# A change to a kernel

A Trainium2 kernel in raw Bass. Each change is traced through the code before it is run; then its result is given, and at the end why.

## The inputs

From the reference program:

~~~python
D_MODEL = 2048
BATCH = 1
SEQ = 256
DEPTH = 2
DEC_BATCH = 1
DEC_SEQ = 64
PAST_LEN = 512
CHUNK = 64
QBLOCK = 128
HEAD_DIM = 64
MIX_WIDTH = D_MODEL
GROUP_WIDTH = MIX_WIDTH // 4
A_HEADS = GROUP_WIDTH // HEAD_DIM
A_KV_HEADS = 2
A_WINDOW = 128
A_WIN_CHUNKS = A_WINDOW // CHUNK
B_HEADS = 4
B_QK_DIM = 64
B_V_DIM = GROUP_WIDTH // B_HEADS
C_HEADS = 8
C_Q_RANK = 384
C_KV_RANK = 128
C_NOPE = 64
C_ROPE = 32
C_V_DIM = GROUP_WIDTH // C_HEADS
ROPE_THETA = 10000.0
D_HEADS = 8
D_HEAD_DIM = GROUP_WIDTH // D_HEADS
D_FF = 4 * D_MODEL
PLE_DIM = 256
NORM_EPS = 1e-6
NEG = -1e30
IN_SPLITS = (A_HEADS * HEAD_DIM, A_KV_HEADS * HEAD_DIM, A_KV_HEADS * HEAD_DIM,
             B_HEADS * 2 * B_QK_DIM, B_HEADS * 2 * B_QK_DIM, B_HEADS * B_V_DIM,
             C_Q_RANK, C_KV_RANK, C_ROPE,
             D_HEADS * D_HEAD_DIM, D_HEADS * D_HEAD_DIM, D_HEADS * D_HEAD_DIM, D_HEADS)
IN_WIDTH = sum(IN_SPLITS)
kernel_name = 'hybrid_stream_encoder_step'
~~~

The reference program's inputs, by name, type and shape:

~~~text
x_prompt: float32 [1, 256, 2048]
x_sample: float32 [1, 64, 2048]
p_prompt: float32 [2, 1, 256, 256]
p_sample: float32 [2, 1, 64, 256]
cache_a_k: float32 [2, 1, 128, 2, 64]
cache_a_v: float32 [2, 1, 128, 2, 64]
cache_b_k: float32 [2, 1, 512, 4, 2, 64]
cache_b_v: float32 [2, 1, 512, 4, 128]
cache_c_kv: float32 [2, 1, 512, 128]
cache_c_krope: float32 [2, 1, 512, 32]
cache_d_k: float32 [2, 1, 512, 8, 64]
cache_d_v: float32 [2, 1, 512, 8, 64]
cache_d_logf: float32 [2, 1, 512, 8]
g_mix: float32 [2, 2048]
w_in: float32 [2, 2048, 4392]
a_gq: float32 [2, 64]
a_gk: float32 [2, 64]
a_sinks: float32 [2, 8]
b_gq: float32 [2, 64]
b_gk: float32 [2, 64]
b_lq1: float32 [2, 64]
b_lk1: float32 [2, 64]
b_lq2: float32 [2, 64]
b_lk2: float32 [2, 64]
b_gout: float32 [2, 128]
c_gcq: float32 [2, 384]
c_wq_up: float32 [2, 384, 768]
c_gckv: float32 [2, 128]
c_wkv_up: float32 [2, 128, 1024]
c_gqn: float32 [2, 64]
c_gkn: float32 [2, 64]
c_gqr: float32 [2, 32]
c_gkr: float32 [2, 32]
d_gq: float32 [2, 64]
d_gk: float32 [2, 64]
d_bf: float32 [2, 8]
w_out: float32 [2, 2048, 2048]
g_mlp: float32 [2, 2048]
w_up: float32 [2, 2048, 8192]
w_down: float32 [2, 8192, 2048]
g_ple: float32 [2, 2048]
w_ple: float32 [2, 256, 2048]
w_ple_gate: float32 [2, 2048, 2048]
~~~

## The kernel

This version passes the check below. Parts that the changes do not touch are left out, as marked.

~~~python
import concourse.bass as bass
from concourse import mybir
from contextlib import ExitStack
DM, SEQ, DSEQ, PAST, DEPTH = 2048, 256, 64, 512, 2
TOK = SEQ + DSEQ
CHUNK, WINDOW = 64, 128
HD = 64
ROPE, CQR, CKVR = 32, 384, 128
FF, PLE = 8192, 256
EPS = 1e-6
NEG = -1e30
KB = DM // 128
UK = 2
RING = 4
# ... lines 15 to 24 left out
VOFF, _n = {}, 0
for _name, _w in VECS:
# ... lines 27 to 29 left out
GROUPS = "AABBCCDD"
MAPS = 4
# ... lines 32 to 36 left out
def build(nc, I, O):
# ... lines 38 to 41 left out
    with ctx:
        f32r = mybir.dt.float32r
        top = [nc.sbuf_base + (-nc.sbuf_base) % 64]
        def sb(name, shape, dtype=f32, at=None):
            words = 1
            for n in shape[1:]:
                words *= n
            if at is None:
                at = top[0]
                top[0] += 4 * (words + (-words) % 8)
            return nc.alloc_sbuf_tensor_at(name, shape, dtype, offset=at)
        def sem(name):
            return ctx.enter_context(nc.semaphore(name))
        x = sb("x", [128, KB, TOK])
        at = top[0]
        xg = sb("xg", [128, KB * TOK + 64])
        xhi = sb("xhi", [128, KB, TOK], f32r, at)
        at = top[0]
        hid = sb("hid", [128, KB, TOK])
        hhi = sb("hhi", [128, KB, TOK], f32r, at)
        ring = sb("ring", [128, RING, 1024])
# ... lines 63 to 67 left out
        arena = sb("arena", [128, KB * TOK])
        proj_bd = arena[:, 0:3 * 1536].rearrange("p (t n) -> p t n", t=3)
        plout = arena[:, :].rearrange("p (b n) -> p b n", b=KB)
# ... lines 71 to 88 left out
        at = top[0]
        proj_ac = sb("proj_ac", [128, 3, 768], at=at)
# ... lines 91 to 105 left out
        end, top[0] = top[0], region
        cqT_pad = cqT[:, 3 * TOK:]
        whi = sb("whi", [128, RING, 1024], f32r)
# ... lines 109 to 115 stand in the diff
        ps = ctx.enter_context(nc.psum_tensor("ps", [128, 8, 512], f32))
        psf = ps[:, :, :].rearrange("p b n -> p (b n)")
        ident = table[:, T_ID:T_ID + 128]
# ... lines 119 to 124 left out
            w = dict(VECS)[name]
            return vec[:, VOFF[name]:VOFF[name] + w]
        raw_loaded = [sem(f"raw_loaded{i}") for i in range(RING)]
# ... lines 128 to 133 stand in the diff
        hi_ready = sem("hi_ready")
        lo_ready = sem("lo_ready")
        acc_ready = sem("acc_ready")
# ... lines 137 to 142 left out
        proj_copied = sem("proj_copied")
# ... lines 144 to 186 left out
        pad_cleared = sem("pad_cleared")
        cleared = sem("cleared")
        pe_passed = sem("pe_passed")
# ... lines 190 to 196 stand in the diff
        N_RMS = 2 + FG
        SLOPE_A = [2.0 ** -(h + 1) for h in range(8)]
        SLOPE_B = [2.0 ** -(2 * (h + 1)) for h in range(4)]
        WIN = {"A": [(0, 8, 2, 512, 0), (1, 4, 4, 256, 512)],
               "B": [(2, 8, 2, 512, 0), (3, 8, 2, 512, 512), (4, 8, 2, 512, 1024)],
               "C": [(5, 8, 2, 512, 0), (6, 2, 16, 40, 512)],
               "D": [(7, 8, 2, 512, 0), (8, 8, 2, 512, 512), (9, 8, 2, 512, 1024)]}
        CHUNK_AT = {c[0]: c for cs in WIN.values() for c in cs}
# ... lines 205 to 223 stand in the diff
                    AT[_j, _place], _todo = _todo[:_n], _todo[_n:]
# ... lines 225 to 232 stand in the diff
        N_NORM = len(NORM)
        PREP = {}
        for j, g in enumerate(GROUPS):
# ... lines 236 to 247 left out
        KEXTENT = {"A": HD, "B": HD, "C": CEXT, "D": DEXT}
# ... lines 249 to 263 left out
        def kdT(j):
            return kT[0:KEXTENT[GROUPS[j]], :, :]
# ... lines 266 to 273 left out
        def query_src(j, m, t):
            g, hh = GROUPS[j], j % 2
# ... lines 276 to 278 left out
        def new_key_src(j, m, t):
            g, hh = GROUPS[j], j % 2
            if g == "A":
                return proj(g)[:, t, 512 + hh * HD:512 + (hh + 1) * HD]
            if g == "B":
                return proj(g)[:, t, 512 + hh * 256 + m * HD:512 + hh * 256 + (m + 1) * HD]
            return kext_of(g)[:, (5, 6, 4)[t], m, :]
        def cached_key_src(j, m, t):
            g = GROUPS[j]
            return kcache[:, t, m * HD:(m + 1) * HD] if g in "AB" else kext_of(g)[:, t, m, :]
        def values(j, col, w, t):
            g, hh = GROUPS[j], j % 2
# ... lines 291 to 299 left out
        def _(sp):
            def load(l, q4, u, dst_cols, src, tail=False):
                s = u % RING
                if tail:
                    sp.wait_ge(lo_ready, l * TAIL + 4 * q4 + u + 1 - TAIL0 - RING)
                else:
                    sp.wait_ge(unit_used, l * UNITS + 4 * q4 + u + 1)
                dst = ring[:, s, 0:dst_cols]
# ... lines 308 to 318 stand in the diff
            sp.dma_start(arena[0:DSEQ, 0:DM], I["x_sample"][0, :, :]).then_inc(x_loaded, 16)
            with sp.Fori(0, DEPTH) as l:
                for i, (no, u) in enumerate(STREAM):
                    if no == "lat":
                        hh, part = u // 3, u % 3
                        c0 = hh * 384 + part * 192
                        src = (I["c_wq_up"][l, :, c0:c0 + 192].rearrange("(a p) n -> p a n", p=128) if part < 2
# ... lines 326 to 331 stand in the diff
                    if ncol == 40:
# ... lines 333 to 351 stand in the diff
                             hid[:, :, :].rearrange("p a b -> p (a b)")[:, tile * DM:(tile + 1) * DM]).then_inc(x_loaded, 16)
            sp.wait_ge(y_copied, 12)
            sp.dma_start(O["y_sample"][0, :, :], arena[0:DSEQ, 0:DM]).then_inc(x_loaded, 16)
            sp.wait_ge(x_loaded, 96)
# ... lines 356 to 358 left out
        def _(pool):
            def hold(s, value):
                pool.wait_ge(s, value)
                pool.sem_inc(pool_passed, 1)
            pool.dma_start(table[:, :], I["table"]).then_inc(table_loaded, 16)
            pool.sem_inc(proj_free, 1)
            for t, val in ((ones[:, :], 1.0), (eps[:, :], EPS), (xg[:, KB * TOK:], 0.0),
# ... lines 366 to 368 left out
            with pool.Fori(0, DEPTH) as l:
                hold(job_out, l * 8 + 1)
                with nc.allow_non_contiguous_dma("feature-major gains"):
                    pool.dma_start(gains[:, 0, :], I["g_mix"][l, :].rearrange("(a p) -> p a", p=128)).then_inc(mix_loaded, 16)
                hold(half_free, l * CHUNKS + 2)
                nc.gpsimd.memset(cqT_pad, 0.0).then_inc(pad_cleared, 1)
                for name, w in VECS:
                    src = I[name][l, :] if name != "lam_init" else I["lam_init"][l, :]
                    pool.dma_start(vec[:, VOFF[name]:VOFF[name] + w], src.partition_broadcast(128)).then_inc(vec_loaded, 16)
                with nc.allow_non_contiguous_dma("feature-major gains"):
                    for i, name in enumerate(("g_mlp", "g_ple")):
                        pool.dma_start(gains[:, 1 + i, :], I[name][l, :].rearrange("(a p) -> p a", p=128)).then_inc(vec_loaded, 16)
                pool.dma_start(flog[:, 0:4, :], I["cache_d_logf"][l, 0, :, :].rearrange("(t p) h -> p t h", p=128))\
                    .then_inc(fc_loaded, 16)
                def loads(j):
                    g, hh = GROUPS[j], j % 2
                    if j:
                        hold(prep_full, l * N_PREP + prep_no(j - 1, len(PREP[j - 1])))
                    if g == "A":
                        pool.dma_start(kcache[:, 3, 0:HD], I["cache_a_k"][l, 0, :, hh, :]).then_inc(kc_loaded, 16)
                    elif g in "BD":
                        src = (I["cache_b_k"][l, 0].rearrange("(t p) h c d -> p t (h c d)", p=128) if g == "B"
                               else I["cache_d_k"][l, 0].rearrange("(t p) h d -> p t (h d)", p=128))
                        pool.dma_start(kcache[:, :, :], src[:, :, hh * 256:(hh + 1) * 256]).then_inc(kc_loaded, 16)
                    elif hh == 0:
                        pool.dma_start(kcache[:, :, 0:CKVR], I["cache_c_kv"][l, 0].rearrange("(t p) d -> p t d", p=128))\
                            .then_inc(kc_loaded, 16)
                        pool.dma_start(kcache[:, :, CKVR:CKVR + ROPE],
                                       I["cache_c_krope"][l, 0].rearrange("(t p) d -> p t d", p=128)).then_inc(kc_loaded, 16)
                    hold(job_out, l * 8 + j + 1)
                    if g == "A":
                        pool.dma_start(vtok[:, 3, 0:HD], I["cache_a_v"][l, 0, :, hh, :]).then_inc(vc_loaded, 16)
# ... lines 401 to 445 left out
                pool.dma_start(otmp[:, 0:2, :], I["p_prompt"][l, 0].rearrange("(t p) n -> p t n", p=128)).then_inc(ple_loaded, 16)
                pool.dma_start(otmp[0:DSEQ, 2, :], I["p_sample"][l, 0]).then_inc(ple_loaded, 16)
                with pool.Fori(0, TAIL // RING) as u4:
                    for s in range(RING):
                        hold(hi_ready, l * TAIL + RING * u4 + s + 1)
                        nc.gpsimd.tensor_tensor(wlo[:, s, :], ring[:, s, :], whi[:, s, :].bitcast(f32), ALU.subtract)\
# ... lines 452 to 457 left out
        def _(pe):
            mm = nc.tensor.matmul
            def hold(s, value):
                pe.wait_ge(s, value)
                pe.sem_inc(pe_passed, 1)
            def unit(l, n):
                hold(raw_loaded[n % RING], 16 * (l * SLOT + n // RING + 1))
                return ring[:, n % RING, :]
            def tail_unit(l, q4, u):
                hold(lo_ready, l * TAIL + 4 * q4 + u + 1 - TAIL0)
                return [w[:, u % RING, :].rearrange("p (a n) -> p a n", a=UK) for w in (whi, wlo)]
            def product(out, w, k, m, x2, start, stop):
                (hi, lo), (xh, xl), cols = w, x2, slice(m * 128, (m + 1) * 128)
# ... lines 471 to 481 stand in the diff
                        if m == 3 and u == 0 and before_last:
                            before_last()
                        for k in range(nk):
                            last = product(ps[:, 4 * half + m, 0:TOK], w, k, m, src(u * nk + k),
                                           u == 0 and k == 0, u == units - 1 and k == nk - 1)
                        if u == units - 1 and m < 3:
                            last.then_inc(bank_full, 1)
                    last.then_inc(unit_used, 1)
            def x_block(k):
                return xhi[:, k, :], xlo[:, k, :]
            def hid_block(k):
                return hhi[:, k, :], hlo[:, k, :]
            def rms_feature(l, p, half):
                hold(acc_ready, l * 3 + p + 1)
# ... lines 496 to 502 stand in the diff
                    if no == 0:
                        hold(gained, l * KB + min(KB, (u + 1) * nk + 1))
                w, out = ring[:, POS[no, u] % RING, :], ps[:, chunk_bank(no) + t, :]
                if ncol == 40:
                    n = (ROPE, 8)[u]
                    wv, out, blocks, o = w[:, 0:KB * n].rearrange("p (a n) -> p a n", a=KB), out[:, ROPE * u:ROPE * u + n], KB, 0
                else:
                    wv, out, blocks, o = w[:, 0:nk * ncol].rearrange("p (a n) -> p a n", a=nk), out[:, 0:ncol], KB, u * nk
                for k in range(nk):
                    at = (o + k) * TOK + t * 128
                    last = mm(out, xg[:, at:at + 128], wv[:, k, :], start=(o + k == 0), stop=(o + k == blocks - 1))
                if t == 2:
# ... lines 515 to 523 stand in the diff
                g = GROUPS[j] if j != "lat" else None
                for i, (what, m) in enumerate(PREP[j]):
                    b = i % 4
# ... lines 527 to 544 left out
            def latents(l, j):
# ... lines 546 to 552 left out
                w = [unit(l, POS["lat", 3 * hh + i])[:, 0:576].rearrange("p (a n) -> p a n", a=3) for i in range(2)]
                for t in range(3):
                    for i in range(2):
                        for k in range(3):
                            last = mm(ps[:, t, i * 192:(i + 1) * 192], cqT[:, k * TOK + t * 128:k * TOK + t * 128 + 128],
# ... lines 558 to 560 left out
                    else:
                        last.then_inc(unit_used, 2)
                wk = unit(l, POS["lat", 3 * hh + 2])[:, 0:512]
# ... lines 564 to 574 left out
                last.then_inc(unit_used, 1)
            def score_map(l, q):
# ... lines 577 to 579 left out
                k0, ns = PAST - cached_keys(g), samples(g)
# ... lines 581 to 583 left out
                n0 = min(ns, 512)
# ... lines 585 to 660 left out
            for k in range(KB):
# ... lines 662 to 664 left out
                tr(ps[:, k % 8, 128:256], hflat[:, DM + k * 128:DM + (k + 1) * 128])
                tr(ps[:, k % 8, 256:TOK], arena[0:DSEQ, k * 128:(k + 1) * 128]).then_inc(x_full, 1)
            pe.sem_inc(unit_used, RING)
            with pe.Fori(0, DEPTH) as l:
                hold(half_free, l * CHUNKS + 2)
                for no, u, t in pieces("A"):
                    w_in_piece(l, no, u, t)
                    if (no, u, t) == (0, 7, 2):
                        hold(acc_ready, l * 3 + 1)
                        for tile in range(3):
                            last = mm(ps[:, 3, tile:tile + 1], acc[:, tile * 128:(tile + 1) * 128], ones[:, 0:1],
                                      start=True, stop=True)
                        last.then_inc(rms_summed, 1)
                for j, g in enumerate(GROUPS):
                    if j:
                        hold(hid_copied, l * 16 + 2 * j)
                    if j == 4:
# ... lines 682 to 684 left out
                        prep(l, "lat")
# ... lines 686 to 688 left out
                    if j == 6:
                        hold(flog_ready, l + 1)
                        hold(fc_loaded, 16 * (l + 1))
                        for tiles in ([0, 1, 2, 3, 4], [5, 6]):
                            for n, t in enumerate(tiles):
                                rows = DSEQ if t == 4 else 128
                                for e in tiles[:n]:
                                    mm(ps[:, 0, t * 8:(t + 1) * 8], ones[:, :], flog[:, e, :], start=(e == tiles[0]), stop=False)
                                last = mm(ps[:, 0, t * 8:(t + 1) * 8], tri[0:rows, :], flog[0:rows, t, :], start=(n == 0), stop=True)
                        last.then_inc(fcum_full, 1)
                    fill(l, j, "prep")
                    if g in "AB":
                        hold(kc_loaded, 16 * (l * KC[-1] + KC[j]))
                        hold(group_ready, l * 4 + "ABCD".index(g) + 1)
                    else:
                        hold(ext_ready, l * 4 + j - 3)
# ... lines 705 to 718 stand in the diff
                            rms_feature(l, 1, 1)
                    for c in range(4):
                        gemm_chunk(l, 35 + 16 * g + 2 * c, c % 2, 8 + 8 * g + c, hid_block,
                                   before_unit=(lambda u: hold(hid_ready, l * 64 + g * 16 + 2 * u + 2)) if c == 0 else None)
# ... lines 723 to 729 left out
                for c in range(4):
                    hold(half_free, l * CHUNKS + 36 + c + 1)
                    w = tail_unit(l, 91, c)
                    for m in range(4):
                        for k in range(2):
                            last = product(ps[:, 4 * (c % 2) + m, 0:TOK], w, k, m, (pleh[:, k, :], plel[:, k, :]),
                                           k == 0, k == 1)
# ... lines 737 to 743 stand in the diff
                        rms_feature(l, 2, 1)
            hold(half_free, DEPTH * CHUNKS + 2)
            for i in range(12):
# ... lines 747 to 753 left out
        def norm_views(name):
# ... lines 755 to 757 left out
            if name == "C":
                return [(proj_ac[:, :, a:a + w].rearrange("p t (h d) -> p t h d", d=w), 3, 1, w, 3 * i)
                        for i, (a, w) in enumerate(((0, CQR), (CQR, CKVR), (512, ROPE)))]
# ... lines 761 to 764 left out
        def sq_views(name):
            out, at = [], 0
            for _, t, h, w, _ in norm_views(name):
                out.append(sq[:, at:at + t * h * w].rearrange("p (t h d) -> p t h d", t=t, h=h))
                at += t * h * w
            return out
        def prep_target(j, what, m, b):
# ... lines 772 to 777 left out
            K = KEXTENT[GROUPS[j]]
# ... lines 779 to 782 left out
            k0 = PAST - cached_keys(GROUPS[j])
            return kT[0:K, m, k0:PAST], ps[0:K, b, k0:PAST]
# ... lines 785 to 787 left out
        def _(act):
            A = nc.scalar.activation
# ... lines 790 to 793 left out
            def upper_halves(l, n):
                for s in range(RING):
                    act.wait_ge(raw_loaded[s], 16 * (l * SLOT + n + 1))
                    act.wait_ge(unit_used, l * UNITS + RING * n + s + 1)
                    A(whi[:, s, :], ring[:, s, :], ACT.Copy).then_inc(hi_ready, 1)
# ... lines 799 to 802 left out
            def rms_root(l, n, src, dst):
                act.wait_ge(rms_summed, l * N_RMS + n + 1)
                A(dst, src, ACT.Sqrt, bias=eps[:, 0:1], scale=1.0 / DM).then_inc(rms_ready, 1)
# ... lines 806 to 818 left out
            def prep(l, j):
# ... lines 820 to 839 left out
            def attention(l, j):
# ... lines 841 to 857 left out
                for fb in range(2):
                    act.wait_ge(oT_full, l * 16 + 2 * j + fb + 1)
                    A(hid[:, 2 * j + fb, :], ps[:, 4 - fb, 0:TOK], ACT.Copy).then_inc(hid_copied, 1)
            act.wait_ge(cleared, 1)
            with act.Fori(0, DEPTH) as l:
# ... lines 863 to 865 left out
                act.wait_ge(proj_copied, l * N_WIN + 2)
                norm(l, "A")
                for j, g in enumerate(GROUPS):
                    if j == 2:
                        act.wait_ge(lam_in, l + 1)
                        A(lam[:, 2:4], lam[:, 0:2], ACT.Exp).then_inc(lam_exp, 1)
                        act.wait_ge(proj_copied, l * N_WIN + 5)
                        norm(l, "B")
                    if j == 4:
                        act.wait_ge(proj_copied, l * N_WIN + 7)
# ... lines 876 to 880 left out
                        prep(l, "lat")
                    if g == "C":
                        hh = j - 4
                        for i in range(0, 7, 2):
                            if i < 6:
                                act.wait_ge(lat_full, l * 16 + 8 * hh + 2 + i + 1)
                            else:
                                act.wait_ge(unit_used, l * UNITS + POS["lat", 3 * hh + 2] + 1 + RING)
# ... lines 889 to 895 left out
                    if j == 6:
                        act.wait_ge(proj_copied, l * N_WIN + 10)
# ... lines 898 to 905 stand in the diff
                    rms_root(l, 1 + g, ps[:, 7, 0:TOK], rroot[:, :])
                    with act.Fori(3, 16) as i:
                        upper_halves(l, 27 + 16 * g + i)
                for i in range(9):
                    upper_halves(l, 91 + i)
# ... lines 911 to 917 left out
        def _(dve):
# ... lines 919 to 921 left out
            def done(ins):
                count[0] += 1
                ins.then_inc(step, 1)
                dve.wait_ge(step, here[0] + count[0])
# ... lines 926 to 928 left out
            def add(out, a, b):
                return V.tensor_tensor(out, a, b, ALU.add)
            def squares_pass(l, chunks):
                dve.wait_ge(half_free, l * CHUNKS + 2 + chunks)
                done(mul(hid[:, :, :], x[:, :, :], x[:, :, :]))
                V.tensor_reduce(acc[:, 0:TOK], hid[:, :, :].rearrange("p b t -> p t b"), X, ALU.add).then_inc(acc_ready, 1)
            def gain_split(l, p, chunks):
                dve.wait_ge(half_free, l * CHUNKS + 2 + chunks)
                for b in range(0, KB, 2):
                    for i in range(2):
                        last = V.tensor_scalar(xhi[:, b + i, :], x[:, b + i, :], gains[:, p, b + i:b + i + 1], None, ALU.mult)
                    done(last)
                    for i in range(2):
                        V.scalar_tensor_tensor(out=xlo[:, b + i, :], in0=x[:, b + i, :], scalar=gains[:, p, b + i:b + i + 1],
                                               in1=xhi[:, b + i, :].bitcast(f32), op0=ALU.mult, op1=ALU.subtract)\
                            .then_inc(split_ready, 1)
            def copy_chunk(l, no):
                _, units, nk, ncol, c0 = CHUNK_AT[no]
                g = [g for g in "ABCD" if CHUNK_AT[no] in WIN[g]][0]
                if no == WIN[g][0][0]:
                    dve.wait_ge(proj_free, l * 4 + {"A": 1, "B": 1, "C": 2, "D": 3}[g])
                for t in range(3):
                    if t < 2:
                        dve.wait_ge(proj_full, l * 2 * N_WIN + 2 * no + t + 1)
                    else:
                        dve.wait_ge(unit_used, l * UNITS + POS[no, units - 1] + 1 + RING)
                    if no == 0 and t == 0:
                        dve.wait_ge(rms_ready, l * N_RMS + 1)
                        done(V.reciprocal(rtok[:, :], rroot[:, 0:3]))
                    last = V.tensor_scalar(proj(g)[:, t, c0:c0 + ncol], ps[:, chunk_bank(no) + t, 0:ncol],
                                           rtok[:, t:t + 1], None, ALU.mult)
                last.then_inc(proj_copied, 1)
            def filled(l, j, place):
# ... lines 962 to 967 stand in the diff
                for (_, t, h, w, o), s in zip(norm_views(name), sq_views(name)):
                    last = V.tensor_reduce(ssq[:, o:o + t * h], s, X, ALU.add)
# ... lines 970 to 972 left out
                done(V.reciprocal(rstd[:, 0:tot], root[:, 0:tot]))
# ... lines 974 to 976 left out
                done(last)
# ... lines 978 to 981 left out
            def rope(x1, x2, c, s, a, b):
                mul(a, x2, s)
                done(mul(b, x1, s))
                mul(x1, x1, c)
                done(mul(x2, x2, c))
                V.tensor_tensor(x1, x1, a, ALU.subtract)
                return add(x2, x2, b)
            def prep(l, j):
# ... lines 990 to 994 left out
            def bias_and_max(l, j, maps):
                g, hh = GROUPS[j], j % 2
                for m in maps:
# ... lines 998 to 1000 left out
                    if g in "AB":
                        slope = (SLOPE_A[hh * 4 + m] if g == "A" else SLOPE_B[hh * 2 + m // 2]) / scale_of(g)
                        nd = T_NDA if g == "A" else T_NDB
                        for n, lo, hi, c in ((DSEQ, 0, ns, T_NDS + 576 - ns), (128, 576, 704, nd + 128), (128, 704, 960, nd)):
                            last = V.scalar_tensor_tensor(out=S[0:n, lo:hi], in0=table[0:n, c:c + hi - lo], scalar=slope,
                                                          in1=S[0:n, lo:hi], op0=ALU.mult, op1=ALU.add)
                        done(last)
# ... lines 1008 to 1016 left out
                    if g == "A":
                        sink = v("a_sinks")[:, q:q + 1].broadcast_to([128, 3])
                        done(V.tensor_tensor(mx[:, q, :], mx[:, q, :], sink, ALU.max))
                        V.tensor_tensor(es[:, q, :], sink, mx[:, q, :], ALU.subtract).then_inc(sink_ready, 1)
                    V.tensor_scalar(sm[:, q, :], mx[:, q, :], -scale_of(g), None, ALU.mult).then_inc(shift_ready, 1)
            def attention(l, j):
# ... lines 1023 to 1026 left out
                for i, it in enumerate(its):
# ... lines 1028 to 1032 left out
                    if g == "A":
                        done(add(sums[:, q, :], sums[:, q, :], es[:, q, :]))
                    done(V.reciprocal(rinv[:, q:q + len(maps), :], sums[:, q:q + len(maps), :]))
                    if g == "B":
                        done(V.tensor_scalar(rinv[:, q + 1, :], rinv[:, q + 1, :], lam[:, 5:6], None, ALU.mult))
                        P0, P1 = prob[:, q % 4, :], prob[:, q % 4 + 1, :]
                        spans = ((0, 576, DSEQ), (576, 704, 128), (704, 960, 128))
                        for t, (lo, hi, n) in enumerate(spans):
                            last = V.tensor_scalar(P1[0:n, lo:hi], P1[0:n, lo:hi], rinv[0:n, q + 1, t:t + 1], None, ALU.mult)
                        done(last)
                        for t, (lo, hi, n) in enumerate(spans):
                            last = V.scalar_tensor_tensor(out=P0[0:n, lo:hi], in0=P0[0:n, lo:hi], scalar=rinv[0:n, q, t:t + 1],
                                                          in1=P1[0:n, lo:hi], op0=ALU.mult, op1=ALU.subtract)
# ... lines 1046 to 1056 left out
                    if g == "B":
# ... lines 1058 to 1060 left out
                    if g == "B" or it != its[-1]:
                        last.then_inc(out_copied, 1)
                    else:
                        done(last)
                        V.tensor_copy(otmp[:, 0, 0:1], otok[:, 0, 0:1]).then_inc(out_copied, 1)
                    filled(l, j, f"V{i}")
                if g == "B":
# ... lines 1068 to 1071 left out
                filled(l, j, "out")
            def block_done(l, n0, no, m, units=8):
                if m < 3:
# ... lines 1075 to 1083 stand in the diff
                last.then_inc(half_free, 1)
            V.memset(ps[:, :, :], 0.0).then_inc(x_copied, 1)
            dve.sem_inc(job_out, 1)
            dve.wait_ge(cleared, 1)
            for k in range(KB):
                dve.wait_ge(x_full, k + 1)
                last = V.tensor_copy(x[:, k, :], ps[:, k % 8, 0:TOK])
                if k < KB - 1:
# ... lines 1092 to 1094 left out
            with dve.Fori(0, DEPTH) as l:
# ... lines 1096 to 1104 left out
                done(mul(otmp[:, 0, HD:2 * HD], v("b_lq2"), v("b_lk2")))
                V.tensor_reduce(lam[:, 0:2], otmp[:, 0, 0:2 * HD].rearrange("p (a d) -> p a d", a=2), X, ALU.add)\
# ... lines 1107 to 1110 left out
                for j, g in enumerate(GROUPS):
                    if j == 2:
                        dve.wait_ge(lam_exp, l + 1)
                        done(V.tensor_tensor(lam[:, 4:5], lam[:, 2:3], lam[:, 3:4], ALU.subtract))
                        done(add(lam[:, 5:6], lam[:, 4:5], vec[:, VOFF["lam_init"]:VOFF["lam_init"] + 1]))
                        norm(l, "B")
                        gain(heads("B", 0, 512), v("b_gq"), 3, 8, HD)
                        gain(heads("B", 512, 1024), v("b_gk"), 3, 8, HD).then_inc(group_ready, 1)
                    if j == 4:
# ... lines 1120 to 1122 left out
                        done(mul(proj_ac[:, :, 512:544], proj_ac[:, :, 512:544],
# ... lines 1124 to 1134 left out
                        V.tensor_scalar(d, u, 1.0, 1e-30, ALU.subtract, ALU.add).then_inc(fz_ready, 1)
# ... lines 1136 to 1148 left out
                    if g == "C":
                        hh = j - 4
                        for t in range(3):
                            if t < 2:
                                dve.wait_ge(lat_full, l * 16 + 8 * hh + t + 1)
                            else:
                                dve.wait_ge(unit_used, l * UNITS + POS["lat", 3 * hh + 1] + 1 + RING)
# ... lines 1156 to 1180 left out
                    if j == 6:
                        norm(l, "D")
                        gain(heads("D", 0, 512), v("d_gq"), 3, 8, HD)
                        gain(heads("D", 512, 1024), v("d_gk"), 3, 8, HD).then_inc(group_ready, 1)
                        dve.wait_ge(group_ready, 4 * l + 4)
                        dve.wait_ge(fcum_full, l + 1)
                        done(V.tensor_copy(fcum[:, :, :], ps[:, 0, 0:56].rearrange("p (t h) -> p t h", t=7)))
                    if g == "D":
                        hh = j % 2
                        K, Q = kext_of("D"), qext_of("D")
# ... lines 1191 to 1193 left out
                        sel = slice(hh * 4, hh * 4 + 4)
                        V.tensor_copy(K[:, 0:4, :, 0:HD], kcache[:, :, :].rearrange("p t (m d) -> p t m d", m=MAPS))
                        nk = proj_bd[:, :, 512 + hh * 256:768 + hh * 256].rearrange("p t (m d) -> p t m d", m=MAPS)
                        nq = proj_bd[:, :, hh * 256:(hh + 1) * 256].rearrange("p t (m d) -> p t m d", m=MAPS)
                        V.tensor_copy(K[:, 4:5, :, 0:HD], nk[:, 2:3, :, :])
                        V.tensor_copy(K[:, 5:7, :, 0:HD], nk[:, 0:2, :, :])
# ... lines 1200 to 1205 left out
                            .then_inc(ext_ready, 1)
                    prep(l, j)
                    filled(l, j, "prep")
# ... lines 1209 to 1221 stand in the diff
                with dve.Fori(0, FG) as g:
                    here[0] = l * STEPS + g * UP_STEPS
                    at0 = count[0]
                    dve.wait_ge(rms_ready, l * N_RMS + g + 2)
                    V.reciprocal(rfeat[:, :], rroot[:, :]).then_inc(inv_ready, 1)
                    dve.wait_ge(inv_ready, l * (FG + 1) + g + 1)
                    for c in range(4):
                        for m in range(4):
                            block_done(l, TAIL0 + 32 + 64 * g + 8 * c, 4 + 8 * g + c, m)
                            ins = V.scalar_tensor_tensor(out=t0[:, m % 2, :], in0=ps[:, 4 * (c % 2) + m, 0:TOK], scalar=0.0,
                                                         in1=rfeat[:, :], op0=ALU.max, op1=ALU.mult)
                            if m < 3:
                                done(ins)
                            else:
                                ins.then_inc(half_free, 1)
                                dve.wait_ge(half_free, l * CHUNKS + 2 + 4 + 8 * g + c + 1)
                            mul(hhi[:, 4 * c + m, :], t0[:, m % 2, :], t0[:, m % 2, :])
                            done(mul(t1[:, m % 2, :], t0[:, m % 2, :], t0[:, m % 2, :]))
                            V.tensor_tensor(hlo[:, 4 * c + m, :], t1[:, m % 2, :], hhi[:, 4 * c + m, :].bitcast(f32),
                                            ALU.subtract).then_inc(hid_ready, 1)
                    assert count[0] - at0 == UP_STEPS
                    for c in range(4):
                        add_chunk(l, TAIL0 + 64 + 64 * g + 8 * c, 8 + 8 * g + c, c % 2, 4 * c)
                here[0] = l * STEPS
                count[0] += (FG - 1) * UP_STEPS
                dve.wait_ge(pleT_full, l + 1)
                done(V.tensor_copy(pleh[:, :, :], ps[:, 4:6, 0:TOK]))
                V.tensor_tensor(plel[:, :, :], ps[:, 4:6, 0:TOK], pleh[:, :, :].bitcast(f32), ALU.subtract)\
                    .then_inc(pleT_copied, 1)
                gain_split(l, 2, 4 + 8 * FG)
                for c in range(4):
                    for m in range(4):
                        block_done(l, TAIL0 + 288 + c, 36 + c, m, 1)
                        last = V.tensor_copy(plout[:, 4 * c + m, :], ps[:, 4 * (c % 2) + m, 0:TOK])
                    last.then_inc(half_free, 1)
                squares_pass(l, 4 + 8 * FG)
                dve.wait_ge(rms_ready, l * N_RMS + N_RMS)
                V.reciprocal(rfeat[:, :], rroot[:, :]).then_inc(inv_ready, 1)
                dve.wait_ge(inv_ready, (l + 1) * (FG + 1))
                def finish(b):
                    dve.wait_ge(sig_ready, l * 16 + b + 1)
                    done(mul(plout[:, b, :], t1[:, b % 2, :], plout[:, b, :]))
                    last = add(x[:, b, :], x[:, b, :], plout[:, b, :])
                    if b % 4 == 3:
                        last.then_inc(half_free, 1)
                for b in range(KB):
                    c, m = b // 4, b % 4
                    if b and m == 0:
                        finish(b - 1)
                    block_done(l, TAIL0 + 292 + 8 * c, 40 + c, m)
                    mul(t0[:, b % 2, :], ps[:, 4 * (c % 2) + m, 0:TOK], rfeat[:, :]).then_inc(sig_in, 1)
                    if m:
                        finish(b - 1)
                finish(KB - 1)
                V.memset(lam[:, 7:8], 0.0).then_inc(step, STEPS - count[0])
                dve.wait_ge(half_free, (l + 1) * CHUNKS + 2)
            hflat = hid[:, :, :].rearrange("p a b -> p (a b)")
            for i in range(12):
# ... lines 1280 to 1282 left out
                dst = hflat[:, t * DM + q * 512:t * DM + (q + 1) * 512] if t < 2 else arena[0:DSEQ, q * 512:(q + 1) * 512]
                V.tensor_copy(dst, ps[0:n, i % 8, :]).then_inc(y_copied, 1)
OUTS = [("y_prompt", (1, SEQ, DM)), ("y_sample", (1, DSEQ, DM)),
# ... lines 1286 to 1293 left out
def constants():
# ... lines 1295 to 1308 left out
    half = ROPE // 2
    inv = np.float32(10000.0) ** (-np.arange(half, dtype=np.float32) / np.float32(half))
    for tile, first in enumerate((0, 128, PAST)):
        ang = ((first + p).astype(np.float32)[:, None] * inv).astype(np.float32)
# ... lines 1313 to 1316 left out
def kernel(**inputs):
# ... lines 1318 to 1321 left out
    arrays, I, O = {}, {}, {}
    for name, a in {**inputs, **constants()}.items():
        a = np.ascontiguousarray(a)
        arrays[f"in_{name}"] = a
        I[name] = nc.dram_tensor(f"in_{name}", a.shape, mybir.dt.from_np(a.dtype), kind="ExternalInput").ap()
    for name, shape in OUTS:
        O[name] = nc.dram_tensor(f"out_{name}", shape, mybir.dt.float32, kind="ExternalOutput").ap()
# ... lines 1329 to 1331 left out
~~~

## The check

Each version is built for the chip and then run in the instruction-level simulator with its race detector on. The run must end, and the outputs must be finite and agree with the reference within bounds. A version can fail by a data race, a semaphore race, a deadlock, NaN or inf, wrong values, a read of memory that it has not written, or a refusal by the build. The simulator fills memory that was never written with NaN and refuses most reads of bytes that still belong to an earlier tile.

## Change 1, to the kernel above

~~~diff
--- before.py
+++ after.py
@@ -109,7 +109,7 @@
         wlo = sb("wlo", [128, RING, 1024], f32r)
         at = top[0]
         xlo = sb("xlo", [128, KB, TOK], f32r)
-        htmp = sb("htmp", [128, 2, 4, TOK], f32r, at)
+        htmp = sb("htmp", [128, 4, TOK], f32r, at)
         hlo = sb("hlo", [128, KB, TOK], f32r)
         assert max(end, top[0]) <= nc.sbuf_usable_end
         sq = prob[:, :, :].rearrange("p a b -> p (a b)")
@@ -128,6 +128,8 @@
         unit_used = sem("unit_used")
         bank_full = sem("bank_full")
         half_free = sem("half_free")
+        wout_full = sem("wout_full")
+        wout_added = sem("wout_added")
         hid_ready = sem("hid_ready")
         gained = sem("gained")
         split_ready = sem("split_ready")
@@ -190,7 +192,7 @@
         pool_passed = sem("pool_passed")
         step = sem("dve_step")
         block = ctx.enter_context(nc.Block())
-        UNITS, TAIL0 = 400, 76
+        UNITS, TAIL0 = 400, 100
         TAIL = UNITS - TAIL0
         SLOT = UNITS // RING
         CHUNKS = 44
@@ -205,19 +207,22 @@
         N_WIN = len(CHUNK_AT)
         FILL = {0: {"prep": 6, "copied": 1, "T0": 7, "V0": 1, "T1": 9, "V1": 1, "T2": 7, "V2": 1, "T3": 6, "V3": 1},
                 1: {"prep": 3, "copied": 1, "T0": 4, "V0": 1, "T1": 6, "V1": 1, "T2": 6, "V2": 1, "T3": 6, "V3": 1, "out": 2},
-                2: {"prep": 8, "copied": 1, "T0": 3, "V0": 1, "T1": 3, "V1": 1, "out": 1},
-                3: {"prep": 1, "copied": 1, "T0": 4, "V0": 1, "T1": 2, "V1": 1, "out": 2},
+                2: {"prep": 8, "copied": 1, "T0": 8, "V0": 1, "T1": 6, "V1": 2, "out": 4},
                 4: {"norm": 6, "lat": 9, "copied": 1, "T0": 4, "V0": 1, "T1": 3, "V1": 1, "T2": 4, "V2": 1, "T3": 4,
                     "V3": 1, "out": 1},
                 5: {"lat": 9, "copied": 1, "T0": 2, "V0": 1, "T1": 6, "V1": 1, "T2": 6, "V2": 1, "T3": 6,
                     "V3": 1, "out": 2}}
+        OUT_K = [(0, 4), (4, 12)]
+        OUT_FILL = {3: {"prep": 3, "copied": 1, "T0": 3, "V0": 1, "T1": 3, "V1": 2, "out": 3},
+                    6: {"prep": 3, "T0": 1, "V0": 1, "T1": 1, "T2": 1, "V2": 1, "T3": 1},
+                    7: {"prep": 1, "T0": 1, "V0": 1, "T1": 1, "T2": 1, "V2": 1, "T3": 1}}
         def pieces(g):
             return [(no, u, t) for no, units, _, _, _ in WIN[g] for u in range(units) for t in range(3)]
         AT = {}
         STREAM = [(no, u) for no, u, t in pieces("A") if t == 0]
         for _g, _next in ("AB", "BC", "CD"):
             _todo = pieces(_next)
-            for _j in [j for j, g in enumerate(GROUPS) if g == _g]:
+            for _j in [j for j, g in enumerate(GROUPS) if g == _g and j in FILL]:
                 for _place, _n in FILL[_j].items():
                     if _place == "lat":
                         STREAM += [("lat", 3 * (_j - 4) + i) for i in range(3)]
@@ -225,8 +230,21 @@
                     STREAM += [(no, u) for no, u, t in AT[_j, _place] if t == 0]
                     assert all(x[0] == y[0] for x, y in zip(AT[_j, _place], AT[_j, _place][1:]))
             assert not _todo
+            if _g == "B":
+                STREAM += [("out0", i) for i in range(KB // 2)]
+        STREAM += [("out1", i) for i in range(KB)]
+        OUT_AT = {}
+        for _round, _jobs in enumerate(((3,), (6, 7))):
+            _n = 0
+            for _j in _jobs:
+                for _place, _w in OUT_FILL[_j].items():
+                    OUT_AT[_j, _place] = [(_round, _n + i) for i in range(_w)]
+                    _n += _w
+            assert _n == KB
         assert len(STREAM) == TAIL0
         POS = {unit: i for i, unit in enumerate(STREAM)}
+        def out_bank(b):
+            return 5 + b % 3
         def chunk_bank(no):
             return 0 if no == 1 else 5
         NORM = {n: i for i, n in enumerate(["A", "B", "O2", "O3", "C", "L4", "L5", "D"])}
@@ -308,11 +326,10 @@
                 if len(src.shape) == 3:
                     dst = dst.rearrange("p (a n) -> p a n", a=src.shape[1])
                 sp.dma_start(dst, src).then_inc(raw_loaded[s], 16)
-            def chunk(l, q4, w, rows, cols, ncol, kb, tail=False):
+            def chunk(l, q4, w, rows, cols, ncol, kb):
                 for u in range(KB // kb):
                     src = w[l, bass.ds(rows + u * kb * 128, kb * 128), bass.ds(cols, ncol)]
-                    load(l, q4, u, kb * ncol, src.rearrange("(a p) n -> p a n", p=128),
-                         tail and u >= RING if tail == "first" else tail)
+                    load(l, q4, u, kb * ncol, src.rearrange("(a p) n -> p a n", p=128), True)
             for tile in range(2):
                 sp.dma_start(hid[:, :, :].rearrange("p a b -> p (a b)")[:, tile * DM:(tile + 1) * DM],
                              I["x_prompt"][0, tile * 128:(tile + 1) * 128, :]).then_inc(x_loaded, 16)
@@ -326,6 +343,11 @@
                                else I["c_wkv_up"][l, :, hh * 512:(hh + 1) * 512])
                         load(l, i // RING, i % RING, (576, 576, 512)[part], src)
                         continue
+                    if no in ("out0", "out1"):
+                        (k0, k1), n = OUT_K[int(no[3])], (256, 128)[int(no[3])]
+                        load(l, i // RING, i % RING, (k1 - k0) * n,
+                             I["w_out"][l, k0 * 128:k1 * 128, u * n:(u + 1) * n].rearrange("(a p) n -> p a n", p=128))
+                        continue
                     _, _, nk, ncol, c0 = CHUNK_AT[no]
                     first = {"A": W_A, "B": W_B, "C": W_CL, "D": W_D}[[g for g in WIN if CHUNK_AT[no] in WIN[g]][0]]
                     cols, rows = (first + c0, ncol), (u * nk * 128, nk * 128)
@@ -333,19 +355,22 @@
                         cols, rows = ((W_CR, ROPE), (W_F, 8))[u], (0, DM)
                     src = I["w_in"][l, rows[0]:rows[0] + rows[1], cols[0]:cols[0] + cols[1]]
                     load(l, i // RING, i % RING, nk * cols[1], src.rearrange("(a p) n -> p a n", p=128))
-                chunk(l, 19, I["w_out"], 0, 0, 512, 2, "first")
-                with sp.Fori(1, 4) as c:
-                    chunk(l, 19 + 2 * c, I["w_out"], 0, 512 * c, 512, 2, True)
+                for c in range(4):
+                    for u in range(2):
+                        n, k = 2 * c + u, OUT_K[1][1] + 2 * u
+                        load(l, (TAIL0 + n) // RING, n % RING, 1024,
+                             I["w_out"][l, k * 128:(k + 2) * 128, 512 * c:512 * (c + 1)].rearrange("(a p) n -> p a n", p=128),
+                             n >= RING)
                 with sp.Fori(0, FG) as g:
                     with sp.Fori(0, 4) as c:
-                        chunk(l, 27 + 16 * g + 2 * c, I["w_up"], 0, DM * g + 512 * c, 512, 2, True)
+                        chunk(l, 27 + 16 * g + 2 * c, I["w_up"], 0, DM * g + 512 * c, 512, 2)
                     with sp.Fori(0, 4) as c:
-                        chunk(l, 35 + 16 * g + 2 * c, I["w_down"], DM * g, 512 * c, 512, 2, True)
+                        chunk(l, 35 + 16 * g + 2 * c, I["w_down"], DM * g, 512 * c, 512, 2)
                 for c in range(4):
                     load(l, 91, c, 1024, I["w_ple"][l, :, 512 * c:512 * (c + 1)].rearrange("(a p) n -> p a n", p=128),
                          True)
                 with sp.Fori(0, 4) as c:
-                    chunk(l, 92 + 2 * c, I["w_ple_gate"], 0, 512 * c, 512, 2, True)
+                    chunk(l, 92 + 2 * c, I["w_ple_gate"], 0, 512 * c, 512, 2)
             for tile in range(2):
                 sp.wait_ge(y_copied, 4 * (tile + 1))
                 sp.dma_start(O["y_prompt"][0, tile * 128:(tile + 1) * 128, :],
@@ -471,11 +496,11 @@
                 mm(out, lo[:, k, cols], xh, start=start, stop=False)
                 mm(out, hi[:, k, cols], xl, start=False, stop=False)
                 return mm(out, hi[:, k, cols], xh, start=False, stop=stop)
-            def gemm_chunk(l, q4, half, chunk_no, src, before_unit=None, before_last=None):
-                units, nk = KB // UK, UK
+            def gemm_chunk(l, q4, half, chunk_no, src, before_unit=None, before_last=None, units=KB // UK, first=0):
+                nk = UK
                 hold(half_free, l * CHUNKS + chunk_no + 1)
                 for u in range(units):
-                    w = tail_unit(l, q4, u)
+                    w = tail_unit(l, q4, first + u)
                     if before_unit:
                         before_unit(u)
                     for m in range(4):
@@ -496,7 +521,9 @@
                 mm(ps[:, 4 * half + 3, 0:TOK], ones[:, :], acc[:, 0:TOK], start=True, stop=True).then_inc(rms_summed, 1)
             def w_in_piece(l, no, u, t):
                 _, units, nk, ncol, _ = CHUNK_AT[no]
-                if (u, t) == (0, 0) and no > 1:
+                if (u, t) == (0, 0) and no == WIN["D"][0][0]:
+                    hold(wout_added, l * 2 * KB + KB)
+                elif (u, t) == (0, 0) and no > 1:
                     hold(proj_copied, l * N_WIN + (1 if no == 2 else no))
                 if t == 0:
                     unit(l, POS[no, u])
@@ -515,9 +542,26 @@
                     last.then_inc(unit_used, 1)
                 elif u == units - 1:
                     last.then_inc(proj_full, 1)
+            def w_out_block(l, r, b):
+                if b < 3:
+                    hold(proj_copied, l * N_WIN + (7, 10)[r])
+                else:
+                    hold(wout_added, l * 2 * KB + r * KB + b - 2)
+                k0, k1 = OUT_K[r]
+                per_unit = (2, 1)[r]
+                at = POS[f"out{r}", b // per_unit]
+                if b % per_unit == 0:
+                    unit(l, at)
+                w = ring[:, at % RING, :].rearrange("p (a n) -> p a n", a=k1 - k0)
+                c = b % per_unit * 128
+                for k in range(k0, k1):
+                    last = mm(ps[:, out_bank(b), 0:TOK], w[:, k - k0, c:c + 128], hid[:, k, :], start=(k == k0), stop=(k == k1 - 1))
+                last.then_inc(unit_used if b % per_unit == per_unit - 1 else wout_full, 1)
             def fill(l, j, place):
                 for no, u, t in AT.get((j, place), []):
                     w_in_piece(l, no, u, t)
+                for r, b in OUT_AT.get((j, place), []):
+                    w_out_block(l, r, b)
             def tr(out, in_):
                 return nc.tensor.transpose(out, in_, ident[0:in_.shape[0], 0:in_.shape[0]])
             def prep(l, j):
@@ -705,14 +749,14 @@
                     prep(l, j)
                     attention(l, j)
                 hold(hid_copied, (l + 1) * 16)
-                with pe.Fori(0, 2) as c2:
-                    for h in range(2):
-                        gemm_chunk(l, 19 + 4 * c2 + 2 * h, h, c2 * 2 + h, hid_block,
-                                   before_unit=lambda u: hold(split_ready, l * 48 + 2 * u + 2))
+                hold(wout_added, (l + 1) * 2 * KB)
+                for c in range(4):
+                    gemm_chunk(l, TAIL0 // RING, c % 2, c, lambda k: hid_block(OUT_K[1][1] + k), units=2, first=2 * c,
+                               before_unit=(lambda u: hold(split_ready, l * 36 + 4)) if c == 0 else None)
                 with pe.Fori(0, FG) as g:
                     for c in range(4):
                         gemm_chunk(l, 27 + 16 * g + 2 * c, c % 2, 4 + 8 * g + c, x_block,
-                                   before_unit=(lambda u: hold(split_ready, l * 48 + 16 + 2 * u + 2)) if c == 0 else None,
+                                   before_unit=(lambda u: hold(split_ready, l * 36 + 4 + 2 * u + 2)) if c == 0 else None,
                                    before_last=(lambda: hold(rms_ready, l * N_RMS + g + 2)) if c == 1 else None)
                         if c == 0:
                             hold(half_free, l * CHUNKS + 8 * g + 6)
@@ -737,7 +781,7 @@
                         last.then_inc(bank_full if m < 3 else unit_used, 1)
                 for c in range(4):
                     gemm_chunk(l, 92 + 2 * c, c % 2, 40 + c, x_block,
-                               before_unit=(lambda u: hold(split_ready, l * 48 + 32 + 2 * u + 2)) if c == 0 else None,
+                               before_unit=(lambda u: hold(split_ready, l * 36 + 20 + 2 * u + 2)) if c == 0 else None,
                                before_last=(lambda: hold(rms_ready, l * N_RMS + N_RMS)) if c == 1 else None)
                     if c == 0:
                         hold(half_free, l * CHUNKS + 42)
@@ -898,8 +942,8 @@
                         norm(l, "D")
                     prep(l, j)
                     attention(l, j)
-                with act.Fori(0, 8) as i:
-                    upper_halves(l, 19 + i)
+                for i in range(2):
+                    upper_halves(l, TAIL0 // RING + i)
                 with act.Fori(0, FG) as g:
                     with act.Fori(0, 3) as i:
                         upper_halves(l, 27 + 16 * g + i)
@@ -962,6 +1006,12 @@
                 for no, u, t in AT.get((j, place), []):
                     if t == 2 and u == CHUNK_AT[no][1] - 1:
                         copy_chunk(l, no)
+                for r, b in OUT_AT.get((j, place), []):
+                    if r == 0 and b % 2 == 0:
+                        dve.wait_ge(wout_full, l * KB // 2 + b // 2 + 1)
+                    else:
+                        dve.wait_ge(unit_used, l * UNITS + POS[f"out{r}", b // (2, 1)[r]] + 1 + RING)
+                    add(x[:, b, :], ps[:, out_bank(b), 0:TOK], x[:, b, :]).then_inc(wout_added, 1)
             def norm(l, name):
                 n = l * N_NORM + NORM[name] + 1
                 dve.wait_ge(sq_ready, n)
@@ -1075,9 +1125,9 @@
                     dve.wait_ge(bank_full, l * 3 * CHUNKS + 3 * no + m + 1)
                 else:
                     dve.wait_ge(unit_used, l * UNITS + n0 + units + RING)
-            def add_chunk(l, n0, no, half, blk):
+            def add_chunk(l, n0, no, half, blk, units=8):
                 for m in range(4):
-                    block_done(l, n0, no, m)
+                    block_done(l, n0, no, m, units)
                     d = x[:, blk + m, :] if isinstance(blk, int) else x[:, bass.ds(blk + m, 1), :]
                     s = ps[:, 4 * half + m, 0:TOK] if isinstance(blk, int) else ps[:, 4 * half + m:4 * half + m + 1, 0:TOK]
                     last = add(d, s, d)
@@ -1209,13 +1259,12 @@
                     attention(l, j)
                 assert count[0] < STEPS - 40
                 dve.wait_ge(hid_copied, (l + 1) * 16)
-                for b in range(0, KB, 4):
-                    done(V.tensor_copy(htmp[:, b // 4 % 2, :, :], hid[:, b:b + 4, :]))
-                    done(V.tensor_tensor(hlo[:, b:b + 4, :], hid[:, b:b + 4, :], htmp[:, b // 4 % 2, :, :].bitcast(f32), ALU.subtract))
-                    V.tensor_copy(hhi[:, b:b + 4, :], htmp[:, b // 4 % 2, :, :].bitcast(f32)).then_inc(split_ready, 4)
-                with dve.Fori(0, 2) as c2:
-                    for h in range(2):
-                        add_chunk(l, TAIL0 + 16 * c2 + 8 * h, c2 * 2 + h, h, c2 * 8 + h * 4)
+                own = slice(OUT_K[1][1], KB)
+                done(V.tensor_copy(htmp[:, :, :], hid[:, own, :]))
+                done(V.tensor_tensor(hlo[:, own, :], hid[:, own, :], htmp[:, :, :].bitcast(f32), ALU.subtract))
+                V.tensor_copy(hhi[:, own, :], htmp[:, :, :].bitcast(f32)).then_inc(split_ready, 4)
+                for c in range(4):
+                    add_chunk(l, TAIL0 + 2 * c, c, c % 2, 4 * c, units=2)
                 gain_split(l, 1, 4)
                 squares_pass(l, 4)
                 UP_STEPS = 2 * KB - 4
~~~

### Trace

1. The hunks in order.
 - `htmp` becomes `[128, 4, TOK]` at the base of `xlo`.
 - New semaphores `wout_full` and `wout_added`.
 - `TAIL0` goes from 76 to 100.
 - `FILL` loses job 3 and packs all C pieces into job 2. `OUT_K`, `OUT_FILL`, `OUT_AT`, `out_bank` and the stream units `out0`, `out1` are new.
 - SP: loads for the out units, and 8 tail units of `w_out` instead of 32.
 - PE: `gemm_chunk` gains `units`/`first`; D's first hold moves to `wout_added`; `w_out_block` uses banks 5 to 7.
 - `split_ready` strides go from 48 to 36.
 - ACT: 2 `upper_halves` groups instead of 8.
 - DVE: adds into `x` inside `filled`, a split of `hid` 12 to 15 only, and `add_chunk` with `units=2`.

2. Do the counts close? A has 12 units, B 24, C 10, D 24 and lat 6, which is 76; adding 8 and 16 gives 100 = `TAIL0`. B pieces: job 0 gives 40 and job 1 gives 32, total 72. C: 8+1+8+1+6+2+4 = 30 = 24+6. D: 36+36 = 72. `OUT_FILL` job 3 sums to 16; jobs 6 and 7 give 9+7 = 16. In job 2, 8+1+8+1+6 = 24 ends chunk 5 at T1, and V1 and out hold chunk 6, so the same-chunk assert holds. All build asserts printed here are met.

3. Tail numbering. `UNITS` 400, `SLOT` 100, `TAIL` 300. `w_out` tail unit n has `(100+n)//4` and `n%4`, so it is unit 100+n; n = 0..7 ends at 107, and `w_up` starts at 4*27 = 108. ACT does 2+64+9 = 75 groups, which matches Pool's `TAIL // RING` = 75. For n = 4, SP waits `lo_ready` at 300l+1, so slot 0's raw bytes were split first. PE chunk 3, u=1 waits `lo_ready` at 300l+8 and takes slot 7%4 = 3. The numbering agrees.

4. Can a tail load overwrite a live out1 unit? Units 100..103 wait `unit_used` at 400l+101+n. With the initial 4, the first value means 97 units used, so unit 96 in slot 0 is finished. ACT's `whi` write for unit 100 waits for the same value. Closed.

5. Ring shapes. out0: 4 blocks by 256 = 1024; out1: 8 by 128 = 1024. PE rearranges with a=4 or a=8. For r=0, b=5: unit 2, columns 128..255, and the source columns begin at 512, giving 640 = 5*128. For r=1, b=15: unit 15, source columns 1920. The weights are right. Stream order is B, C, out0, then lat with D, then out1, and PE consumes in jobs 0 to 7 in that order.

6. Is `hid` written before `mm(... hid[:, k, :] ...)`? ACT writes blocks 2j and 2j+1. Job 3 holds `hid_copied` at 16l+6, covering blocks 0..5, and round 0 needs 0..3. Job 6 holds 16l+12, and round 1 needs 4..11. The last four are waited for by DVE at 16(l+1). Three ranges cover K 0..15 once each. `hhi` aliases `hid`, yet DVE's tail split overwrites only 12..15, which no out block reads.

7. PSUM banks. b=0,1,2 go to 5,6,7 after `proj_copied` at 10l+7 (C copied), or 10l+10 in round 1. b=3 goes to bank 5 and waits `wout_added` at 32l+1, which is block 0 added; b=15 goes to 5 and waits 13, block 12. D's first piece waits 32l+16, which follows the C copy since round 0 held it. Before the tail gemm PE waits 32(l+1). One group fills each bank, `start` at k0 and `stop` at k1-1, 320 columns within 512. As the Trainium skill puts it, two engines in one bank and quadrant collide, and these waits keep PE and DVE apart. D attention's own banks are in left-out lines; printed uses are 0 to 4.

8. DVE's waits. Round 0 even b waits `wout_full` at 8l+b/2+1: b=0 gives 1, b=14 gives 8, and PE increments it 8 times a layer. Odd b waits `unit_used` at 400l+POS+1+4, the unit's last block. Round 1 always uses `unit_used`. Does `l * KB // 2` equal 8l? By Python precedence, yes; support for `//` on the loop value is not shown.

9. For `w_out`, each block of `x` is read and written three times on DVE, and the Trainium skill says same-engine read-after-write needs a semaphore. Round 1 add b waits on PE work issued after the hold at 32l+16, so round 0's add completed. The tail add waits on PE after 32(l+1). `gained` at 16l+16 was held by PE in chunk 0, before any add, so the earlier reads that make `xg` are behind too. Ordered.

10. Can PE and DVE wait on each other? In job 3: prep 0..2; copied 3 needs 0 (prep); T0's 6 needs 3 (copied); V0's 7 needs 4 (T0); T1's 10 needs 7 (V0); V1's 12 needs 9 (T1); out's 15 needs 12 (V1). No place holds over 3 blocks, so every need lies in an earlier place. Job 6's b6 at T2 needs b3 at T0; job 7's b9 at prep needs b6. DVE's `copied` and T call sites are left out; the printed `prep`, V and out calls follow the same place order.

11. C's first copy now comes at job 2 T1 instead of job 3 T0, and waits `proj_free` at 4l+2. Where that is raised is left out. D's copy, at job 4 T1, stands in the same relation to B's release as C's now does to A's. No printed cycle.

12. Tail split. `done(V.tensor_copy(htmp...))`, then `hlo`, then `hhi` with +4; PE waits 36l+4. `gain_split` adds 16, so x_block waits run 36l+6 up to 36l+20, and the last pass 36l+22 up to 36l+36. `gain_split` overwrites `xlo`, hence `htmp`, only after `half_free` 44l+6, behind PE's use of `hhi`. `block_done` with m=3: 400l+100+2c+2+4, matching PE's two units. `half_free` still counts 4+32+4+4 = 44.

13. Operand legality: the add takes one PSUM input and one SBUF input, and matmul operands are fp32 from SBUF into PSUM. The Trainium skill allows one PSUM tensor input on VectorE.

14. Weighing: no fault is certain. The riskiest new access is the DVE add into `x` from reused banks 5 to 7, closed by `hold(wout_added, l * 2 * KB + r * KB + b - 2)` and the `wout_full`/`unit_used` waits. The residual risk is a deadlock through the unseen fill call sites. The forecast is a pass.

Verdict before the run: it passes the check (chance of passing: 78 in 100).

### Result

The version deadlocked.

~~~text
DeadlockException: Deadlock detected!
simulate(): machine quiescent with 7 timeline(s) still parked — deadlock:
  Core 0: PE waits for DVE, DVE waits for PE.
  The program has branches, so an instruction said to be still to come may never run.
  Core 0: PE is stuck at I-5625 (EventSemaphore, just before kernel.py:496): half_free (Sem106) is 6 and must be >= 7. DVE I-11331 (TensorTensor, kernel.py:974) adds 1 on each pass of its loop, and DVE is stuck in that loop at I-11523; 19 more instructions would add to it.
  Core 0: DVE is stuck at I-11523 (TensorScalarPtr, kernel.py:1280): unit_used (Sem104) is 128 and must be >= 144. PE I-1764 (Matmult, kernel.py:540) adds 1 on each pass of its loop, and PE is stuck in that loop at I-5625; 205 more instructions would add to it.
  Core 0: PL is stuck at I-1636 (EventSemaphore, just before kernel.py:476): hi_ready (Sem112) is 28 and must be >= 29. ACT I-9054 (Activation, kernel.py:842) adds 1 on each pass of its loop, and ACT is stuck in that loop at I-9175; 51 more instructions would add to it.
  Core 0: ACT is stuck at I-9175 (Activation, kernel.py:842): unit_used (Sem104) is 128 and must be >= 129. PE I-1764 (Matmult, kernel.py:540) adds 1 on each pass of its loop, and PE is stuck in that loop at I-5625; 205 more instructions would add to it.
  Core 0: SP is stuck at I-12300 (FusedRegOps, just before kernel.py:328): lo_ready (Sem113) is 28 and must be >= 29. PL I-1637 (TensorTensor, kernel.py:476) adds 1 on each pass of its loop, and PL is stuck in that loop at I-1636; 3 more instructions would add to it.
~~~

## Trying a fix

DVE at `kernel.py:1280` needs `unit_used` 144 while it is 128. PE needs `half_free` 7 while it is 6, two initial plus four `w_out` chunks. The count 128 is RING plus 124 units: 108 before `w_up` and 16 for its chunks 0 and 1. Chunk 0 ends at 108 + 8 + 4 = 120, but `block_done(l, TAIL0 + 32 + ...)` now asks for 100 + 32 + 8 + 4 = 144. Raising `TAIL0` to 100 shifted this base, while the loads kept 4 * 27 = 108. ACT, Pool and SP wait behind PE. `w_down` starts at 140, `w_ple` at 364 and the gate at 368, so `TAIL0 + 64`, `+ 288` and `+ 292` carry the same slip. Each offset must drop by 24. Restoring `TAIL0` would break `len(STREAM) == TAIL0`; the four offsets are the fault.

~~~diff
--- before.py
+++ after.py
@@ -1277,5 +1277,5 @@
                     for c in range(4):
                         for m in range(4):
-                            block_done(l, TAIL0 + 32 + 64 * g + 8 * c, 4 + 8 * g + c, m)
+                            block_done(l, TAIL0 + 8 + 64 * g + 8 * c, 4 + 8 * g + c, m)
                             ins = V.scalar_tensor_tensor(out=t0[:, m % 2, :], in0=ps[:, 4 * (c % 2) + m, 0:TOK], scalar=0.0,
                                                          in1=rfeat[:, :], op0=ALU.max, op1=ALU.mult)
@@ -1291,5 +1291,5 @@
                     assert count[0] - at0 == UP_STEPS
                     for c in range(4):
-                        add_chunk(l, TAIL0 + 64 + 64 * g + 8 * c, 8 + 8 * g + c, c % 2, 4 * c)
+                        add_chunk(l, TAIL0 + 40 + 64 * g + 8 * c, 8 + 8 * g + c, c % 2, 4 * c)
                 here[0] = l * STEPS
                 count[0] += (FG - 1) * UP_STEPS
@@ -1301,5 +1301,5 @@
                 for c in range(4):
                     for m in range(4):
-                        block_done(l, TAIL0 + 288 + c, 36 + c, m, 1)
+                        block_done(l, TAIL0 + 264 + c, 36 + c, m, 1)
                         last = V.tensor_copy(plout[:, 4 * c + m, :], ps[:, 4 * (c % 2) + m, 0:TOK])
                     last.then_inc(half_free, 1)
@@ -1318,5 +1318,5 @@
                     if b and m == 0:
                         finish(b - 1)
-                    block_done(l, TAIL0 + 292 + 8 * c, 40 + c, m)
+                    block_done(l, TAIL0 + 268 + 8 * c, 40 + c, m)
                     mul(t0[:, b % 2, :], ps[:, 4 * (c % 2) + m, 0:TOK], rfeat[:, :]).then_inc(sig_in, 1)
                     if m:
~~~

The bases become 108, 140, 364 and 368, equal to 4 * 27, 4 * 35, 4 * 91 and 4 * 92. The last gate chunk then waits for 400l + 404, exactly the layer's 400 units plus RING. No count or space changes. The run already passed all of layer 0's fills and `w_out` chunks, so what remains is the rest of the tail, layer 1 and the numeric comparison. A hidden fault there is possible but has no printed sign. Chance of passing: 89 in 100.

The patched version passed the check.

The run confirms that the four rebased waits end the deadlock and that both layers finish with outputs within bounds; the patched version was not run on a chip. The patch cures the fault. It gives up no overlap and no part of the change, since the waits name the units that PE computes. The four lines ran together, so no run tested one alone. The printed code shows no other place to mend.

## Why change 1 failed

The deciding rule, from the code, is that a wait must be reachable by increments issued before the waiter blocks their source. Before the change `TAIL0` was 76 and `w_out` took 32 tail units, so `TAIL0 + 32` met `w_up` at 108 and the offsets agreed with the fixed chunk numbers. A chip would hang too: the Trainium skill's hang guide names unsatisfiable semaphore waits as a usual cause.

The trace in hindsight. Step 12 failed. It checked `block_done` only for the tail `add_chunk` (`units=2`) and stopped at `w_out`. Step 3 had already found where `w_up` starts, but no step set that against the unchanged DVE lines, which are printed in the kernel. Step 3's "The numbering agrees" was therefore too wide: it holds for the SP, ACT, Pool and PE numbers it compared, but not for DVE's `block_done` waits after `w_out`. Putting 100 into `TAIL0 + 32 + 64 * g + 8 * c` and comparing the wait with what PE reaches before its `half_free` hold would have shown the block. For `TAIL0 + 292` at l=0 and c=3 the wait is 100+292+24+8+4 = 428, where the layer ends at 404.

Step 14's "no fault is certain" is therefore false, and its residual risk, the fill call sites, is not where the deadlock arose. Step 7's 13 for b=15 holds for round 0 of layer 0; round 1 waits for 29 there.

To carry over. When a change moves a base constant, substitute the new value into every unchanged line that adds an offset to that constant, and compare the resulting wait with what the producer can reach before it blocks.
